# A change to a kernel

A Trainium2 kernel in raw Bass. Each change is traced through the code before it is run; then its result is given, and at the end why.

## The inputs

From the reference program:

~~~python
D_MODEL = 1024
BATCH = 1
SEQ = 256
DEPTH = 2
CHUNK = 64
Q_BLOCK = 128
MLA_HEADS = 8
MLA_NOPE = 64
MLA_ROPE = 32
MLA_V = 64
Q_LORA = 384
KV_LORA = 256
ROPE_THETA = 10000.0
SB_HEADS = 8
SB_DIM = 64
C_HEADS = 16
C_DIM = 64
LEFT_CHUNKS = 8
BAND = (LEFT_CHUNKS + 1) * CHUNK
REL_CLIP = 256
D_FF = -(-8 * D_MODEL // (3 * 256)) * 256
EVEN_IN = Q_LORA + KV_LORA + MLA_ROPE + 3 * SB_HEADS * SB_DIM
MIX_EVEN = MLA_HEADS * MLA_V + SB_HEADS * SB_DIM
MIX_ODD = C_HEADS * C_DIM
N_EVEN = (DEPTH + 1) // 2
N_ODD = DEPTH // 2
RMS_EPS = 1e-6
DEPTH_2 = 1
HEAD_DIM = 64
W_BR = D_MODEL // 2
N_BRANCH = 3
H_A = W_BR // HEAD_DIM
MOBA_BLOCK = 256
MOBA_TOPK = 3
MOBA_QCHUNK = 32
DIL_PAIRS = ((128, 1), (512, 4), (2048, 16))
N_DIL = len(DIL_PAIRS)
H_B = W_BR // HEAD_DIM
DIL_QCHUNK = 64
H_C = W_BR // HEAD_DIM
KV_C = 2
SWA_WINDOW = 128
N_BUCKETS = 32
REL_MAX_DIST = 2048
H_TOT = H_A + N_DIL * H_B + H_C
OFF_A = 0
OFF_B = H_A
OFF_C = H_A + N_DIL * H_B
EPS = 1e-6
def setup_inputs(seed=0):
    out = dict(first_inputs(seed))
    for name, value in second_inputs(seed + 1).items():
        if name != "x":
            out[name + "_2"] = value
    return out
def setup_inputs(seed=0):
    import zlib
    import numpy as np
    out = dict(_drawn_inputs(seed))
    spreads = {}
    factors = {'ev_g_cq': 8.0,
     'ev_g_ckv': 6.355,
     'od_rel_bias': 4.66,
     'ln_g_2': 8.0,
     'qk_g_2': 8.0,
     'sinks_2': 189.834,
     'rel_bias_2': 2.863}
    for name, (base, spread) in spreads.items():
        noise = np.random.default_rng([zlib.crc32(name.encode()), seed]).standard_normal(out[name].shape)
        drawn = base * np.exp(spread * noise) if base else spread * noise
        out[name] = __import__('jax').numpy.asarray(drawn.astype(out[name].dtype))
    for name, factor in factors.items():
        out[name] = (out[name] * factor).astype(out[name].dtype)
    return out
~~~

## The kernel

This version passes the check below. Parts that the changes do not touch are left out, as marked.

~~~python
import math
from contextlib import ExitStack
import numpy as np
import concourse.bass as bass
from concourse import mybir
P = 128
TB = 2
S = TB * P
D = 1024
KT = D // P
FF = 2816
FT = 256
NF = FF // FT
UNIT = 2048
RING = 3
HD = 64
MLA_QK = 96
BR = 512
# ... lines 19 to 22 left out
STICK_TOP = 30.0 * HD ** 0.5
# ... lines 24 to 31 left out
class Ordinals:
    def __init__(self):
# ... lines 34 to 36 left out
        self.pair = 0
        self.turn = 0
        self.bank = 0
# ... lines 40 to 44 left out
def build_program(nc, x, w_in0, g_cq, w_uq, g_ckv, w_ukv, w_out0, w_qkv, rel_band, w_out1, g_mix, g_ffn,
# ... lines 46 to 51 left out
    with ctx:
        def sb(name, shape, dt=f32):
            return ctx.enter_context(nc.sbuf_tensor(name, shape, dt))
        def sem(name):
            return ctx.enter_context(nc.semaphore(name))
        h = sb("h", [P, TB, D])
        uT_hi = sb("uT_hi", [P, KT, S], f32r)
        uT_lo = sb("uT_lo", [P, KT, S], f32r)
        oT_hi = sb("oT_hi", [P, KT, S], f32r)
        oT_lo = sb("oT_lo", [P, KT, S], f32r)
        w_raw = sb("w_raw", [P, RING, UNIT])
        w_hi = sb("w_hi", [P, RING, UNIT], f32r)
        w_lo = sb("w_lo", [P, RING, UNIT], f32r)
        bias = sb("bias", [P, 4, 8, S])
        qkv = sb("qkv", [P, 3, TB, BR])
        qkT = sb("qkT", [P, 4, 512])
        logit = sb("logit", [P, 3, 2, 384])
        prT = sb("prT", [P, 2, 2, 384])
        heads = sb("heads", [P, TB, 40, HD])
        square = sb("square", [P, TB, BR])
        square_flat = square[:, :, :].rearrange("p b c -> p (b c)")
        ident = sb("ident", [P, P])
        m_chunk = sb("m_chunk", [P, S])
# ... lines 75 to 89 left out
        flat_bias = bias[:, :, :, :].rearrange("p a b c -> p (a b c)")
        flat_heads = heads[:, :, :, :].rearrange("p a b c -> p (a b c)")
        flat_qkv = qkv[:, :, :, :].rearrange("p a b c -> p (a b c)")
# ... lines 93 to 99 left out
        keeps = [flat_bias[:, 768 * i:768 * i + 768].rearrange("p (j c) -> p j c", j=2) for i in range(2)]
        sticks = [flat_bias[:, 768 * i:768 * i + 768].rearrange("p (j c) -> p j c", j=2) for i in (2, 3)]
        kT_mla = flat_bias[:, 4352:6400].rearrange("p (t c) -> p t c", t=4)
        k_rot = flat_bias[:, 6400:6464].rearrange("p (b c) -> p b c", b=TB)
        cq = flat_bias[:, 6528:7296].rearrange("p (b c) -> p b c", b=TB)
        ckv = flat_bias[:, 7296:7808].rearrange("p (b c) -> p b c", b=TB)
        q_mla = flat_heads[:, 0:1536].rearrange("p (b n c) -> p b n c", b=TB, c=MLA_QK)
        k_mla = flat_heads[:, 1536:3072].rearrange("p (b n c) -> p b n c", b=TB, c=MLA_QK)
        v_mla = flat_heads[:, 3072:4096].rearrange("p (b c) -> p b c", b=TB)
        swish = flat_bias[:, 2048:5120].rearrange("p (i b c) -> p i b c", i=3, b=TB)
        branch_out = flat_logit[:, 0:1024].rearrange("p (b c) -> p b c", b=TB)
        gain_rows = flat_logit[0:GAIN_ROWS, 0:P]
# ... lines 112 to 117 stand in the diff
        dist_m = flat_heads[0:40, 384:384 + REL]
        acc = [ctx.enter_context(nc.psum_tensor(f"acc{i}", [P, 512], f32)) for i in range(4)]
        pair_ps = ctx.enter_context(nc.psum_tensor("pair_ps", [P, 2, 512], f32))
        turn_ps = ctx.enter_context(nc.psum_tensor("turn_ps", [P, 2, 512], f32))
        qkT_ps, out_ps = acc[2], acc[3][:, :]
        turn_banks = [turn_ps[:, 0, :], turn_ps[:, 1, :]]
# ... lines 124 to 128 left out
        qk_banks = [qkT_ps[:, :]] + acc_banks
# ... lines 130 to 133 left out
        def probs_of(kind, t):
            return mla_probs[t] if kind == "mla" else logit[:, t % 3, :, :]
        def out_bank(kind, t):
            return pair_banks[t % 2] if kind == "mla" or (kind == "band" and t > 3) else out_ps
# ... lines 138 to 163 left out
        qkT_read = sem("qkT_read")
# ... lines 165 to 168 left out
        keep_done = sem("keep_done")
        prT_done = sem("prT_done")
        prT_act = sem("prT_act")
        prT_dve = sem("prT_dve")
        normed = sem("normed")
# ... lines 174 to 179 stand in the diff
        gated = sem("gated")
        gate_exp = sem("gate_exp")
        tab_done = sem("tab_done")
        rel_ready = sem("rel_ready")
        rel_stored = sem("rel_stored")
# ... lines 185 to 190 left out
        def since(e, s, v):
            if isinstance(v, int) and v <= 0:
                return
            e.wait_ge(s, v)
        def key_cols(blk):
            return (slice(0, 128), slice(128, 256)) if blk == 0 else (slice(128, 384), slice(0, 256))
        def back(cols):
            return slice(S - cols.stop, S - cols.start)
        block = ctx.enter_context(nc.Block())
        @block.sync
        def _(sp):
# ... lines 202 to 204 left out
            def load(parts):
                since(sp, lo_done, n.unit - (RING - 1))
# ... lines 207 to 209 left out
            def rows(w, kt0, nkt, cols):
                return w[kt0 * P:(kt0 + nkt) * P, cols].rearrange("(k p) c -> p k c", p=P)
            def view(nkt, width):
                return w_raw[:, n.slot, 0:nkt * width].rearrange("p (k c) -> p k c", k=nkt)
            def chunk_units(w, nkt, cols, width):
                for kt0 in range(0, nkt, 4):
                    m = min(4, nkt - kt0)
                    load([(view(m, width), rows(w, kt0, m, cols))])
            def proj_units(w, order=(0, 2, 4, 6)):
                for kt0 in order:
                    load([(view(2, D), rows(w, kt0, 2, slice(0, D)))])
            def step_units(layer, c):
                for kt0 in (0, 4):
                    v = view(4, 2 * FT)
                    load([(v[:, :, 0:FT], rows(w_gate[layer], kt0, 4, bass.ds(c * FT, FT))),
                          (v[:, :, FT:2 * FT], rows(w_up[layer], kt0, 4, bass.ds(c * FT, FT)))])
# ... lines 226 to 240 left out
            def head_units(w, q0, k_off, half):
                for kt0 in (0, 4):
                    v = view(4, 512)
                    load([(v[:, :, 256 * i:256 * i + 256],
                           rows(w, kt0, 4, bass.ds(q0 + k_off * i + 256 * half, 256))) for i in range(2)])
# ... lines 246 to 273 left out
            for c0 in (6656, 7936):
                chunk_units(w_in2, KT, slice(c0, c0 + 512), 512)
            for i in range(3):
                for half in range(2):
                    c0 = 8448 + D * i + 512 * half
                    chunk_units(w_in2, KT, slice(c0, c0 + 512), 512)
# ... lines 280 to 287 left out
        def _(pool):
# ... lines 289 to 297 left out
            def windows(rows, first, width, count):
                return bass.AP(rows.tensor, first, [[1, P], [width, count], [1, S]])
# ... lines 300 to 316 left out
        def _(pe):
            n = Ordinals()
            n.h, n.fresh, n.late = 0, None, None
            mm, transpose = nc.tensor.matmul, nc.tensor.transpose
# ... lines 321 to 324 left out
            def half_unit(o, x_hi, x_lo, kts, parts, blk, first, last):
# ... lines 326 to 329 left out
                for k, kt in enumerate(kts):
# ... lines 331 to 335 left out
                    done = mm(o, xl, wh[:, k, :], start=False, stop=last and k == len(kts) - 1)
# ... lines 337 to 339 left out
            def chunk_unit(x_hi, x_lo, kts, width, first, last, between=None):
                pe.wait_ge(lo_done, n.unit + 1)
                parts = unit_parts(len(kts), width)
                for blk in range(TB):
                    if between:
                        between(blk)
                    if first:
                        since(pe, acc_read, n.chunk * 2 + (blk - 1))
                    done = half_unit(acc[blk][:, 0:width], x_hi, x_lo, kts, parts, blk, first, last)
                    if blk == 0 and last:
# ... lines 350 to 352 left out
                if last:
# ... lines 354 to 358 left out
            def proj_half(kts, blk, first, last, ahead=0):
# ... lines 360 to 363 left out
                for k, kt in enumerate(kts):
                    xh, xl = oT_hi[:, kt, tokens(blk)], oT_lo[:, kt, tokens(blk)]
                    for i, (xp, wp) in enumerate(((xh, wh), (xh, wl), (xl, wh))):
                        for half in range(2):
                            done = mm(acc[2 * blk + half][:, :], xp, wp[:, k, 512 * half:512 * half + 512],
                                      start=first and k == 0 and i == 0, stop=last and k == 1 and i == 2)
                if blk == 0 and last:
# ... lines 371 to 374 left out
            def proj_unit(kts, first, last):
                for blk in range(TB):
                    proj_half(kts, blk, first, last)
            def turn(tile, nkt, banks):
                for k in range(nkt):
                    for blk in range(TB):
                        c0 = (k % 2) * S + blk * P
                        done = transpose(banks[k // 2][:, c0:c0 + P], tile(k, blk), ident[:, :])
                    if k % 2 or k == nkt - 1:
                        done.then_inc(turned, 1)
                        n.bank = n.bank + 1
            def turn_part(norm, blk, part):
                for kt in range(4 * part, 4 * part + 4):
                    c0 = (kt % 2) * S + blk * P
                    done = transpose(stream_banks[norm][kt // 2][:, c0:c0 + P], h[:, blk, P * kt:P * kt + P], ident[:, :])
                    if blk == 1 and kt % 2:
                        done.then_inc(turned, 1)
            def turn_input():
# ... lines 393 to 395 left out
                n.fresh = n.bank
                n.bank = n.bank + 4
            def closing_unit(kt0, ahead=0, norm=None):
# ... lines 399 to 401 left out
                def piece(blk, half):
                    for k, kt in enumerate((kt0, kt0 + 1)):
                        xh, xl = oT_hi[:, kt, tokens(blk)], oT_lo[:, kt, tokens(blk)]
                        for j, (xp, wp) in enumerate(((xh, wh), (xh, wl), (xl, wh))):
                            done = mm(acc[2 * blk + half][:, :], xp, wp[:, k, 512 * half:512 * half + 512],
# ... lines 407 to 411 left out
                if norm is not None:
# ... lines 413 to 415 left out
                if norm is not None:
# ... lines 417 to 421 left out
                if norm is None:
# ... lines 423 to 429 left out
                n.fresh = n.bank
                n.bank = n.bank + 4
                n.h = added + 4
            def turn_pair(kind, t, banks=(0,)):
                qkT_ps = qk_banks[banks[t % len(banks)]]
                since(pe, qkT_read, n.turn - min(t, len(banks) - 1))
                turn_tokens(t, qkT_ps)
            def turn_tokens(t, bank):
                for i in range(4):
                    src = qkv[:, i // 2, i % 2, P * (t % 4):P * (t % 4) + P]
                    done = transpose(bank[:, P * i:P * i + P], src, ident[:, :])
                done.then_inc(qkT_done, 1)
                n.turn = n.turn + 1
            def turn_heads(tile, t, bank):
                for i in range(4):
                    done = transpose(bank[0:MLA_QK, P * i:P * i + P], tile[:, i % 2, 2 * t + i // 2, :], ident[:, :])
                done.then_inc(qkT_done, 1)
                n.turn = n.turn + 1
            def logits(kind, t, pair0, turn0):
                pe.wait_ge(qkT_read, turn0 + (t + 1))
                since(pe, logit_read, pair0 + t)
                for j in range(2):
                    if kind == "mla":
                        q, k = [tile[0:MLA_QK, t, S * j:S * j + S] for tile in (qkT, kT_mla)]
                    else:
                        q, k = [qkT[HD * j:HD * j + HD, t % 4, S * i:S * i + S] for i in range(2)]
                    mm(pair_ps[:, j, 0:128], q[:, 0:128], k[:, 0:128], start=True, stop=True)
                    done = mm(pair_ps[:, j, 128:384], q[:, 128:256], k, start=True, stop=True)
                done.then_inc(logit_done, 1)
            def turn_probs(kind, t, pair0):
                if kind == "mla" or kind == "band":
# ... lines 461 to 463 left out
                since(pe, prT_act, pair0 + t)
                since(pe, prT_dve, pair0 + t)
                for j in range(2):
                    for i in range(3):
                        done = transpose(turn_ps[:, j, P * i:P * i + P], probs_of(kind, t)[:, j, P * i:P * i + P],
                                         ident[:, :])
                done.then_inc(prT_done, 1)
            def values(kind, t, pair0):
# ... lines 472 to 494 stand in the diff
                if lag <= s < 4 + lag:
                    turn_probs(kind, s - lag, pair0)
                if lag < s:
                    values(kind, s - lag - 1, pair0)
            def group_ready(qk, copied):
                pe.wait_ge(qk_ready, qk)
                pe.wait_ge(acc_read, copied)
# ... lines 502 to 508 stand in the diff
                    for k0 in (0, 4):
                        def between(blk, s=s):
                            if s == 0 and blk == 1:
                                group_ready(qk, copied)
# ... lines 513 to 518 stand in the diff
                        if s == 1:
                            turn_pair(kind, 3)
# ... lines 521 to 526 stand in the diff
                    for step in between[blk]:
                        step()
                chunk_unit(x_hi, x_lo, kts, width, first, last, run)
            def chunk_of(width, *between):
                for i, k0 in enumerate((0, 4)):
                    halves(uT_hi, uT_lo, range(k0, k0 + 4), width, k0 == 0, k0 == 4, between[2 * i:2 * i + 2])
            def output_piece(kt0, i, blk, halves=(0, 1), first=False, last=False):
# ... lines 534 to 537 left out
                for k, kt in enumerate((kt0, kt0 + 1)):
                    xh, xl = oT_hi[:, kt, tokens(blk)], oT_lo[:, kt, tokens(blk)]
                    for j, (xp, wp) in enumerate(((xh, wh), (xh, wl), (xl, wh))):
                        for half in halves:
                            done = mm(acc[2 * blk + half][:, :], xp, wp[:, k, 512 * half:512 * half + 512],
                                      start=first and k == 0 and j == 0, stop=last and k == 1 and j == 2)
                return done
            def band_mixer():
                pair0, turn0, copied = n.pair, n.turn, 2 * n.chunk
                def turned(t, after):
                    def run():
                        pe.wait_ge(acc_read, copied + after)
                        since(pe, qkT_read, turn0 + t)
                        turn_tokens(t, qkT_ps[:, :])
                    return run
                def logs(t):
                    return lambda: logits("band", t, pair0, turn0)
                def probs(t):
                    return lambda: turn_probs("band", t, pair0)
                def vals(t):
                    def run():
                        pe.wait_ge(acc_read, copied + (6 if t < 4 else 12))
# ... lines 560 to 570 left out
                pe.wait_ge(out_read, pair0 + 4)
                pe.wait_ge(qkT_read, turn0 + 8)
# ... lines 573 to 584 left out
                pe.wait_ge(out_read, pair0 + 6)
                output_piece(4, 2, 0)
                output_piece(4, 2, 1).then_inc(unit_used, 1)
                n.pair = pair0 + 8
                pe.wait_ge(out_read, n.pair)
                closing_unit(6, 3, FFN1)
            def first_mixer():
                def distances():
                    pe.wait_ge(consts, CONSTS)
                    pe.wait_ge(gains_set, 2)
                    mm(acc[2][0:40, 0:REL], tabT[:, :], onehot[:, :], start=True, stop=True).then_inc(tab_done, 1)
                def stick_turns(t0, copied):
                    def run():
                        pe.wait_ge(acc_read, copied)
                        if t0 == 0:
                            pe.wait_ge(rel_ready, 1)
                        else:
                            pe.wait_ge(turned_lo, n.bank)
# ... lines 603 to 614 left out
                def turn_cq():
                    pe.wait_ge(acc_read, 4)
                    pe.wait_ge(qkT_read, 2)
                    turn(lambda k, blk: cq[:, blk, P * k:P * k + P], 3, side_banks)
                def turn_ckv():
                    pe.wait_ge(acc_read, 8)
                    pe.wait_ge(qkT_read, 3)
# ... lines 622 to 632 left out
                def turn_mla(tile, t, i):
                    before = {3: 1, 4: 2, 7: 6}
                    if i in before:
                        pe.wait_ge(qkT_read, 4 + before[i])
                    turn_heads(tile, t, mla_banks[i])
                order = (4, 6, 0, 2)
                def turn_probs_and_values(t):
                    if t == 0:
                        pe.wait_ge(logit_read, 8)
                    values("mla", t, 4)
                    turn_probs("mla", t + 1, 4)
                def out_piece(i, blk, halves=(0, 1), first=False, last=False):
                    return output_piece(order[i], i, blk, halves, first, last)
# ... lines 646 to 651 left out
                pe.wait_ge(turned_lo, n.bank - 1)
                halves(oT_hi, oT_lo, range(3), 384, True, True, (none, (sb_values(0),)))
                halves(oT_hi, oT_lo, range(3), 384, True, True, ((sb_probs(2),), (sb_values(1),)))
                pe.wait_ge(turned_lo, n.bank)
# ... lines 656 to 662 left out
                pe.wait_ge(out_read, 4)
                pe.wait_ge(qkT_read, 4 + 3)
                out_piece(0, 1, first=True)
                turn_keys(1)
                logits("mla", 0, 4, 8)
# ... lines 668 to 670 left out
                logits("mla", 1, 4, 8)
                out_piece(1, 0, (0,))
                turn_keys(3)
                logits("mla", 2, 4, 8)
                out_piece(1, 0, (1,))
                pe.wait_ge(qkT_read, 12)
                turn_probs("mla", 0, 4)
                logits("mla", 3, 4, 8)
# ... lines 679 to 681 left out
                pe.wait_ge(out_read, 6)
# ... lines 683 to 685 left out
                values("mla", 3, 4)
                n.pair = 8
                pe.wait_ge(out_read, 8)
                closing_unit(2, 3, FFN0)
            def swiglu(norm):
                n0, b0 = n.written, n.bank
# ... lines 692 to 702 left out
                def turn_hidden(c):
                    pe.wait_ge(u_ready, n0 + c + 1)
                    since(pe, turned_lo, b0 + c)
                    turn(lambda k, blk: hid[:, blk, P * k:P * k + P], 2, turn_banks)
                def down(c, first, last):
                    pe.wait_ge(turned_lo, b0 + c + 1)
                    proj_unit((0, 1), first, last)
# ... lines 710 to 724 left out
                n.written, n.bank = n0 + NF, b0 + NF
                closing_unit(0, norm=norm)
            pe.wait_ge(tables, TABLES)
            transpose(acc[3][:, 0:GAIN_ROWS], gain_rows, ident[0:GAIN_ROWS, 0:GAIN_ROWS])
            transpose(acc[3][0:32, 64:104], tab, ident[0:40, 0:40]).then_inc(tables_T, 1)
# ... lines 730 to 733 left out
            swiglu(LN2)
            project((512, 512, 512))
            u0, c0, p0, t0 = n.unit, n.chunk, n.pair, n.turn
            with pe.Fori(0, 3) as g:
                n.unit, n.chunk, n.pair, n.turn = u0 + g * 6, c0 + g * 3, p0 + g * 4, t0 + g * 4
# ... lines 739 to 745 stand in the diff
                n.written += 1
                pe.wait_ge(u_ready, n.written)
                o = heads[:, :, HEAD0[i]:HEAD0[i] + 8, :].rearrange("p b n d -> p b (n d)")
                turn(lambda k, blk: o[:, blk, P * k:P * k + P], 4, turn_banks)
                for half in range(2):
                    if i or half:
                        chunk(uT_hi, uT_lo, KT, 512)
                    pe.wait_ge(turned_lo, n.bank)
# ... lines 754 to 758 left out
            pe.wait_ge(turned_lo, n.bank)
# ... lines 760 to 763 left out
            pe.wait_ge(turned_lo, n.bank)
# ... lines 765 to 767 left out
        def _(act):
# ... lines 769 to 773 left out
            small = [(ident[:, :], identity),
# ... lines 775 to 780 left out
                     (gain_rows[QK_COL:QK_COL + 6, 0:HD], qk_g), (gain_rows[QK_COL:QK_COL + 6, HD:P], qk_g),
# ... lines 782 to 784 left out
            act.add_instruction(mybir.InstLoadActFuncSet(
                name=nc.get_next_instruction_name(), engine=mybir.EngineType.Activation,
                act_func_set_id=LN_EXP_TABLES, ins=[], outs=[]))
# ... lines 788 to 791 left out
            def round_unit(ahead=2, width=UNIT):
                slot = (n.slot + ahead) % RING
                act.wait_ge(raw_full[slot], raw_target(n, ahead))
                since(act, unit_used, n.unit + ahead - (RING - 1))
                activation(w_hi[:, slot, 0:width], w_raw[:, slot, 0:width], ACT.Copy).then_inc(hi_done, 1)
            def raw_target(n, ahead):
                return n.raw_base + ((n.raw_local + ahead) // RING + 1) * 32
            def slot_step(width=UNIT, ahead_exists=True):
# ... lines 800 to 807 left out
            def split_banks(dst, kt0, nkt, banks, norm=None):
                for k0 in range(0, nkt, 2):
                    m = min(2, nkt - k0)
                    act.wait_ge(turned, n.bank + 1)
                    if norm is None:
                        done = activation(dst[:, kt0 + k0:kt0 + k0 + m, :].rearrange("p k t -> p (k t)"),
                                          banks[k0 // 2][:, 0:m * S], ACT.Copy)
                    else:
                        for k in range(k0, k0 + m):
                            c = GAIN_COL[norm] + k + (kt0 if norm not in (CQ, CKV) else 0)
                            done = activation(dst[:, kt0 + k, :], banks[k0 // 2][:, (k - k0) * S:(k - k0 + 1) * S],
                                              ACT.Copy, scale=gain_T[:, c:c + 1])
                    done.then_inc(turned_hi, 1)
                    n.bank = n.bank + 1
# ... lines 822 to 833 left out
            def stream_norm(norm, gains=None):
                gains = norm if gains is None else gains
                split_banks(uT_hi, 0, 4, stream_banks[gains], gains)
# ... lines 837 to 839 left out
                split_banks(uT_hi, 4, 4, stream_banks[gains][2:], gains)
# ... lines 841 to 861 left out
            def plain(dst, width=512):
                return lambda blk: [(dst(blk), acc[blk][:, 0:width], ACT.Copy, scale_of(blk))]
            def copy_pair(kind, t, pair0, banks=(0,)):
                qkT_ps = qk_banks[banks[t % len(banks)]]
                act.wait_ge(qkT_done, n.turn + 1)
                if kind == "last":
                    activation(qkT[:, t, 0:S], qkT_ps[:, 0:S], ACT.Copy, scale=g_now[:, 0:1])
                    activation(qkT[:, t, S:2 * S], qkT_ps[:, S:2 * S], ACT.Copy,
                               scale=g_now[:, 1:2]).then_inc(qkT_read, 1)
                else:
                    activation(qkT[:, t, :], qkT_ps[:, :], ACT.Copy).then_inc(qkT_read, 1)
                n.turn = n.turn + 1
            def keep_odds(t):
                odds, keep = logit[:, t % 3, :, :], keeps[t % 2]
                act.wait_ge(logit_read, t + 1)
                link(activation(odds, odds, ACT.Exp, scale=HD ** -0.5))
                since(act, prob_done, t - 1)
                link(activation(keep, odds, ACT.Ln, bias=1.0))
                activation(keep, keep, ACT.Exp, scale=-1.0).then_inc(keep_done, 1)
            def exponentiate(kind, t, pair0, head0):
                act.wait_ge(max_done, pair0 + (t + 1) - 4)
                pr = probs_of(kind, t)
                for blk in range(TB):
                    cols = key_cols(blk)[0]
                    for j in range(2):
                        head = slice(2 * (t % 4) + j, 2 * (t % 4) + j + 1)
                        done = activation(pr[:, j, cols], pr[:, j, cols], ACT.Exp,
                                          bias=negmax8[:, blk, head], accum_out=total8[:, blk, head])
                done.then_inc(prob_done, 1)
            def copy_probs(t, pair0):
                act.wait_ge(prT_done, pair0 + (t + 1))
                activation(prT[:, t % 2, 0, :], turn_ps[:, 0, 0:384], ACT.Copy).then_inc(prT_act, 1)
# ... lines 894 to 902 stand in the diff
                    copy_probs(s - 2, pair0)
            def project(chunks, early=0):
                s = 0
                later = None
                for done in chunks:
                    for _ in range(2):
                        if s >= early:
                            slot_step()
                        if later:
                            later()
# ... lines 913 to 924 stand in the diff
                        later()
# ... lines 926 to 936 stand in the diff
                if later:
                    later()
                n.pair = pair0 + 4
            def copy_part(blk, copies):
                copy_block(blk, copies)
                if blk == 1:
                    n.chunk = n.chunk + 1
            def heads_copy(half):
                def run(blk):
                    dst = qkv[:, 0:2, blk, 256 * half:256 * half + 256]
                    copy_part(blk, [(dst, acc[blk][:, :].rearrange("p (i c) -> p i c", i=2), ACT.Copy,
                                     scale_of(blk))])
                return run
            def v_copy(blk):
                copy_part(blk, [(qkv[:, 2, blk, :], acc[blk][:, :], ACT.Copy, scale_of(blk))])
            def turned_copy(dst, bank):
                act.wait_ge(qkT_done, n.turn + 1)
                activation(dst, bank[0:dst.shape[0], :], ACT.Copy).then_inc(qkT_read, 1)
                n.turn = n.turn + 1
            def band_mixer():
                pair0 = n.pair
                def turned(t):
                    turned_copy(qkT[:, t % 4, :], qkT_ps[:, :])
# ... lines 960 to 963 left out
                def outs(t):
                    round_outputs("band", t, pair0, 0)
# ... lines 966 to 989 left out
                outs(0)
# ... lines 991 to 993 left out
                outs(1)
# ... lines 995 to 997 left out
                outs(2)
# ... lines 999 to 1001 left out
                outs(3)
# ... lines 1003 to 1020 left out
                outs(4)
                probs(6)
                slot_step()
                outs(5)
                probs(7)
                outs(6)
                slot_step()
                outs(7)
                n.pair = pair0 + 8
                slot_step()
            def first_mixer():
                def cq_copy(blk):
                    copy_part(blk, [(cq[:, blk, :], acc[blk][:, 0:384], ACT.Copy, scale_of(blk))])
                def ckv_copy(blk):
                    copy_part(blk, [(ckv[:, blk, :], acc[blk][:, 0:256], ACT.Copy, scale_of(blk)),
                                    (k_rot[:, blk, :], acc[blk][:, 256:288], ACT.Copy, scale_of(blk))])
                def uq_copy(i):
                    def run(blk):
                        copy_part(blk, [(q_mla[:, blk, 4 * i:4 * i + 4, :].rearrange("p n c -> p (n c)"),
                                         acc[blk][:, 0:384], ACT.Copy, scale_of(blk))])
                    return run
                def ukv_copy(i):
                    def run(blk):
                        src = acc[blk][:, :].rearrange("p (n c) -> p n c", c=128)
                        copy_part(blk, [(k_mla[:, blk, 4 * i:4 * i + 4, 0:HD], src[:, :, 0:HD], ACT.Copy, scale_of(blk)),
                                        (v_mla[:, blk, 256 * i:256 * i + 256].rearrange("p (n c) -> p n c", c=HD),
                                         src[:, :, HD:128], ACT.Copy, scale_of(blk))])
# ... lines 1048 to 1152 left out
            def head_norm(i):
                since(act, summed, n.sums)
                act.wait_ge(acc_read, n.chunk * 2)
                activation(square[:, :, :], qkv[:, i, :, :], ACT.Square).then_inc(squared, 1)
                n.squares = n.squares + 1
                n.sums = n.sums + 1
            def head_root():
                act.wait_ge(summed, n.sums)
                root_of(stat[:, 0, :], stat[:, 4, :], stat[:, 2, :], HD)
# ... lines 1162 to 1168 left out
            def window_kv():
                since(act, qkT_done, n.turn)
                since(act, out_done, n.used)
                def copies(blk):
                    def four(dst, c0):
                        return (dst.rearrange("p (g r d) -> p g r d", g=2, r=4),
                                acc[blk][:, c0:c0 + 128].rearrange("p (g d) -> p g d", g=2)
                                .unsqueeze(2).broadcast_to([P, 2, 4, HD]), ACT.Copy, scale_of(blk))
                    return [four(qkv[:, 1, blk, :], 0), four(qkv[:, 2, blk, :], 128)]
# ... lines 1178 to 1181 left out
            def swiglu():
                n0, b0 = n.written, n.bank
                def gate(c):
                    act.wait_ge(unit_used, n.unit)
                    since(act, u_ready, n0 + c)
# ... lines 1187 to 1191 left out
                def split_hidden(c):
                    act.wait_ge(turned, b0 + c + 1)
                    activation(oT_hi[:, 0:2, :].rearrange("p k t -> p (k t)"), turn_ps[:, 0, :], ACT.Copy)\
# ... lines 1195 to 1216 left out
                n.written, n.bank = n0 + NF, b0 + NF
# ... lines 1218 to 1222 left out
            activation(gain_T[:, :], acc[3][:, 0:GAIN_ROWS], ACT.Copy).then_inc(gains_set, 1)
            activation(tabT[:, :], acc[3][0:32, 64:104], ACT.Copy).then_inc(gains_set, 1)
# ... lines 1225 to 1229 left out
            for group, row in enumerate((0, 2, 2, 2, 4)):
                done = activation(g_col[:, 2 * group:2 * group + 2], gain_T[:, QK_COL + row:QK_COL + row + 2], ACT.Copy)
# ... lines 1232 to 1251 left out
            n.used = n.pair
            project([copy_and_norm(0), copy_and_norm(1), copy_qkv(2)], early=1)
            u0, c0, p0, t0, local0, base0 = n.unit, n.chunk, n.pair, n.turn, n.raw_local, n.raw_base
            own0, s0, q0, r0 = own[0], n.sums, n.squares, n.roots
            with act.Fori(0, 3) as g:
                n.unit, n.chunk, n.pair, n.turn = u0 + g * 6, c0 + g * 3, p0 + g * 4, t0 + g * 4
# ... lines 1258 to 1260 left out
                project_and_attend([copy_and_norm(0), copy_and_norm(1), copy_qkv(2)], "last", g * 8, g * 2)
            n.unit, n.chunk, n.pair, n.turn = u0 + 18, c0 + 9, p0 + 12, t0 + 12
# ... lines 1263 to 1269 left out
            def swish_gate(i):
                def done():
                    if i == 0:
                        act.wait_ge(max_done, 24)
                        act.wait_ge(summed, n.sums)
                    since(act, swish_done, i)
                    copy_chunk(lambda blk: [(square[:, blk, :], acc[blk][:, :], ACT.Exp, scale_of(blk, -1)),
                                            (swish[:, i, blk, :], acc[blk][:, :], ACT.Copy, scale_of(blk))])
                    sigmoid()
                return done
            def factors(i, lo, hi):
                def run():
                    act.wait_ge(comb_d, i + 1)
                    activation(comb[:, lo:hi, :, :], comb[:, lo:hi, :, :], ACT.Exp).then_inc(comb_a, 1)
                return run
            def gate_exponentials(step):
                since(act, swish_done, 3) if step == 0 else act.wait_ge(gated, step)
                copy_chunk(lambda blk: [(square[:, blk, :], acc[blk][:, :], ACT.Exp, scale_of(blk, -1))])
# ... lines 1288 to 1294 stand in the diff
                    split_banks(oT_hi, 4 * (i % 2), 4, turn_banks)
                for half in range(2):
                    step = 2 * i + half
                    if step:
                        for _ in range(2):
                            slot_step()
                        gate_exponentials(step)
# ... lines 1302 to 1306 left out
                    copy_chunk(lambda blk: [(branch_out[:, blk, :], acc[blk][:, :], ACT.Copy, 1.0)])
# ... lines 1308 to 1312 left out
        def _(dve):
# ... lines 1314 to 1321 left out
            def split_unit(ahead=2, width=UNIT):
# ... lines 1323 to 1326 left out
            def slot_step(width=UNIT, ahead_exists=True):
# ... lines 1328 to 1330 left out
            def split_banks(hi, lo, kt0, nkt, banks, norm=None):
                for k0 in range(0, nkt, 2):
                    m = min(2, nkt - k0)
                    dve.wait_ge(turned_hi, n.bank + 1)
                    if norm is None:
                        a, b = [t[:, kt0 + k0:kt0 + k0 + m, :].rearrange("p k t -> p (k t)") for t in (lo, hi)]
                        done = v.tensor_tensor(a, banks[k0 // 2][:, 0:m * S], b.bitcast(f32), ALU.subtract)
                    else:
                        for k in range(k0, k0 + m):
                            c = GAIN_COL[norm] + k + (kt0 if norm not in (CQ, CKV) else 0)
                            done = v.scalar_tensor_tensor(
                                lo[:, kt0 + k, :], banks[k0 // 2][:, (k - k0) * S:(k - k0 + 1) * S],
                                gain_T[:, c:c + 1], hi[:, kt0 + k, :].bitcast(f32), ALU.mult, ALU.subtract)
                    done.then_inc(turned_lo, 1)
                    n.bank = n.bank + 1
# ... lines 1346 to 1352 left out
            def row_scales(norm, width, times=None):
# ... lines 1354 to 1357 left out
                if times is not None:
# ... lines 1359 to 1390 left out
            def maxima(kind, t, pair0, head0, bias_of):
                pr = probs_of(kind, t)
                dve.wait_ge(logit_done, pair0 + (t + 1))
                since(dve, prT_done, pair0 + max(t - 2, 0) if kind != "mla" else pair0)
                scale = (MLA_QK if kind == "mla" else HD) ** -0.5
                for blk in range(TB):
                    cols, mask_cols = key_cols(blk)
                    done = v.scalar_tensor_tensor(pr[:, :, cols][:, :, ::-1], pair_ps[:, :, cols][:, :, ::-1], scale,
# ... lines 1399 to 1401 left out
                for blk in range(TB):
                    done = v.tensor_reduce(negmax8[:, blk, 2 * (t % 4):2 * (t % 4) + 2], pr[:, :, key_cols(blk)[0]],
                                           op=ALU.max, axis=AX.X, negate=True)
                done.then_inc(max_done, 1)
            def stick_odds(t):
                pr = logit[:, t % 3, :, :]
                dve.wait_ge(logit_done, t + 1)
                since(dve, prT_done, t - 2)
                for blk in range(TB):
                    cols, mask_cols = key_cols(blk)
                    done = v.scalar_tensor_tensor(pr[:, :, cols], pair_ps[:, :, cols], STICK_TOP,
# ... lines 1413 to 1424 left out
            def stick_weights(t):
                pr = logit[:, t % 3, :, :]
                v.tensor_tensor(pr, pr, sticks[t % 2], ALU.mult).then_inc(prob_done, 1)
            def copy_probs(t, pair0):
                dve.wait_ge(prT_done, pair0 + (t + 1))
                v.tensor_copy(prT[:, t % 2, 1, :], turn_ps[:, 1, 0:384]).then_inc(prT_dve, 1)
            def normalise(kind, t, pair0):
                dve.wait_ge(prob_done, pair0 + (t + 1))
                link(v.reciprocal(rtotal[:, t % 2, :, :], total8[:, :, 2 * (t % 4):2 * (t % 4) + 2]))
                for blk in range(TB):
                    for j in range(2):
                        pr = probs_of(kind, t)[:, j, key_cols(blk)[0]]
                        done = v.tensor_scalar_mul(pr, pr, rtotal[:, t % 2, blk, j:j + 1])
                done.then_inc(normed, 1)
            def outputs(kind, t, pair0, kt0):
                dve.wait_ge(out_hi, pair0 + (t + 1))
# ... lines 1441 to 1448 stand in the diff
                    v.tensor_copy(total[:, :, bass.ds(head0, 8)], total8[:, :, :])
            def attention_step(kind, s, pair0, head0, bias_of):
                if s < 4:
# ... lines 1452 to 1459 stand in the diff
                    return bias[:, 2 + t // 4, 2 * (t % 4):2 * (t % 4) + 2, back(cols)]
                def tops(t):
                    maxima("band", t, pair0, None, table)
                def norm(t):
                    normalise("band", t, pair0)
                def probs(t):
                    copy_probs(t, pair0)
                def outs(t):
# ... lines 1468 to 1484 left out
                outs(0)
                probs(2)
                slot_step()
                outs(1)
                probs(3)
                outs(2)
                slot_step()
                outs(3)
# ... lines 1493 to 1506 left out
                outs(4)
                probs(6)
                slot_step()
                outs(5)
                probs(7)
                outs(6)
                slot_step()
                outs(7)
                n.pair = pair0 + 8
# ... lines 1516 to 1521 left out
                    if s in done:
                        done[s]()
            def project_and_attend(units, kind, head0=0, bias_of=None, done={}, prefetch=(UNIT,) * 6, after_unit={}):
                for s in range(6):
                    if s < units:
                        slot_step(prefetch[s])
# ... lines 1528 to 1533 stand in the diff
            def head_sums():
                n.squares = n.squares + 1
                dve.wait_ge(squared, n.squares)
                n.sums = n.sums + 1
                v.tensor_reduce(stat[:, 0, :], square[:, :, :].rearrange("p b (n d) -> p (b n) d", d=HD),
                                op=ALU.add, axis=AX.X).then_inc(summed, 1)
            def head_norm(i):
                def run():
                    dve.wait_ge(summed, n.sums)
                    sharpen(stat[:, 0, :], stat[:, 1, :], stat[:, 2, :], stat[:, 3, :], HD)
                    q = qkv[:, i, :, :].rearrange("p b (n d) -> p (b n) d", d=HD)
                    v.tensor_tensor(q, q, stat[:, 2, :].unsqueeze(2).broadcast_to([P, 16, HD]), ALU.mult)\
                        .then_inc(qk_ready, 1)
                    n.qk = n.qk + 1
                    dve.wait_ge(qk_ready, n.qk)
                return run
            n.sums, n.qk = 0, 0
# ... lines 1551 to 1556 left out
            def first_mixer():
                def key_turns():
                    x = k_rot[:, :, :].unsqueeze(2)
                    def out(t):
                        for blk in range(TB):
                            done = v.tensor_tensor(k_mla[:, blk, :, HD:MLA_QK], x[:, blk, :, :].broadcast_to([P, 8, 32]),
# ... lines 1563 to 1565 left out
                def query_turns():
                    dve.wait_ge(acc_read, 14)
                    x = q_mla[:, :, :, HD:MLA_QK]
# ... lines 1569 to 1616 left out
                maxima("mla", 0, 4, 0, mask)
                maxima("mla", 1, 4, 0, mask)
                normalise("mla", 0, 4)
                maxima("mla", 2, 4, 0, mask)
                normalise("mla", 1, 4)
                copy_probs(0, 4)
                maxima("mla", 3, 4, 0, mask)
                copy_probs(1, 4)
                normalise("mla", 2, 4)
                outputs("mla", 0, 4, 0)
                slot_step()
                copy_probs(2, 4)
                outputs("mla", 1, 4, 0)
                normalise("mla", 3, 4)
                slot_step()
                copy_probs(3, 4)
                outputs("mla", 2, 4, 0)
                outputs("mla", 3, 4, 0)
                n.pair = 8
                n.qk = 1
            def swiglu(norm):
                n0, b0, e0 = n.handed, n.bank, n.exps
                def gate(c):
# ... lines 1640 to 1647 left out
                    since(dve, turned, b0 + c)
# ... lines 1649 to 1712 left out
            def swish_gate(i):
                n.exps += 1
                dve.wait_ge(gate_exp, n.exps)
                v.tensor_tensor(swish[:, i, :, :], swish[:, i, :, :], square[:, :, :], ALU.mult)\
                    .then_inc(swish_done, 1)
# ... lines 1718 to 1720 left out
            project_and_attend(6, "last", 24, table(3), {1: head_sums, 3: lambda: swish_gate(0), 5: window_keys},
                               prefetch=(UNIT, UNIT, 1024, 1024, UNIT, UNIT), after_unit={2: head_norm(0)})
# ... lines 1723 to 1851 left out
~~~

## The check

Each version is built for the chip and then run in the instruction-level simulator with its race detector on. The run must end, and the outputs must be finite and agree with the reference within bounds. A version can fail by a data race, a semaphore race, a deadlock, NaN or inf, wrong values, a read of memory that it has not written, or a refusal by the build. The simulator fills memory that was never written with NaN and refuses most reads of bytes that still belong to an earlier tile.

## Change 1, to the kernel above

~~~diff
--- before.py
+++ after.py
@@ -112,6 +112,8 @@
         tab = flat_logit[0:40, P:P + 32]
         rot_t = flat_heads[:, 4096:4608].rearrange("p (b n c) -> p b n c", b=TB, c=32)
         m_strict = flat_heads[:, 4608:4864]
+        head_outs = [heads[:, i, 32:36, :].rearrange("p n d -> p (n d)") for i in range(2)]
+        window_outs = [flat_bias[:, 5120 + S * i:5120 + S * i + S] for i in range(2)]
         ones = flat_heads[:, 4864:5120]
         onehot = flat_heads[0:32, 1792:1792 + REL]
         rel_f = flat_heads[0:40, 0:REL]
@@ -174,6 +176,8 @@
         out_done = sem("out_done")
         out_hi = sem("out_hi")
         out_read = sem("out_read")
+        out_copied = sem("out_copied")
+        out_turned = sem("out_turned")
         proj_done = sem("proj_done")
         eps_set = sem("eps_set")
         swish_done = sem("swish_done")
@@ -472,23 +476,22 @@
                 pe.wait_ge(prT_act, pair0 + (t + 1))
                 pe.wait_ge(prT_dve, pair0 + (t + 1))
                 bank = out_bank(kind, t)
-                since(pe, out_read, pair0 + t if bank is out_ps else pair0 + t - 1)
-                for j in range(2):
-                    c0 = P * (t % 4) + HD * j
-                    v0, v1 = [(v_mla[:, blk, c0:c0 + HD] if kind == "mla" else qkv[:, 2, blk, c0:c0 + HD])
-                              for blk in range(TB)]
-                    pr = prT[:, t % 2, j, :]
-                    if kind != "last":
-                        o = bank[HD * j:HD * j + HD, 0:S]
-                        mm(o[:, 0:128], v0, pr[:, 0:128], start=True, stop=True)
-                        mm(o[:, 128:256], v0, pr[:, 128:256], start=True, stop=False)
-                        done = mm(o[:, 128:256], v1, pr[:, 256:384], start=False, stop=True)
-                        continue
-                    o0, o1 = bank[:, HD * j:HD * j + HD], bank[:, P + HD * j:P + HD * j + HD]
-                    mm(o0, pr[:, 0:128], v0, start=True, stop=True)
-                    mm(o1, pr[:, 128:256], v0, start=True, stop=False)
-                    done = mm(o1, pr[:, 256:384], v1, start=False, stop=True)
+                if kind != "last":
+                    since(pe, out_read, pair0 + t if bank is out_ps else pair0 + t - 1)
+                for blk in range(TB):
+                    for j in range(2):
+                        c0 = P * (t % 4) + HD * j
+                        v = v_mla[:, blk, c0:c0 + HD] if kind == "mla" else qkv[:, 2, blk, c0:c0 + HD]
+                        done = mm(bank[HD * j:HD * j + HD, P * blk:S], v,
+                                  prT[:, t % 2, j, S * blk:S * blk + S - P * blk],
+                                  start=blk == 0, stop=blk == 1, skip_group_check=True)
                 done.then_inc(out_done, 1)
+            def turn_outputs(t, pair0, outs):
+                pe.wait_ge(out_copied, pair0 + (t + 1) - 16)
+                pe.wait_ge(out_read, pair0 + t)
+                for blk in range(TB):
+                    done = transpose(out_ps[:, S + P * blk:S + P * blk + P], outs[t % 2][:, P * blk:P * blk + P], ident[:, :])
+                done.then_inc(out_turned, 1)
             def attention_step(kind, s, pair0, turn0, lag=1):
                 if s < 4:
                     logits(kind, s, pair0, turn0)
@@ -502,7 +505,7 @@
             def project(widths):
                 for width in widths:
                     chunk(uT_hi, uT_lo, KT, width)
-            def project_and_attend(widths, kind, qk, copied):
+            def project_and_attend(widths, kind, qk, copied, outs=head_outs):
                 pair0, turn0 = n.pair, n.turn
                 s = 0
                 for width in widths:
@@ -513,6 +516,8 @@
                                 turn_pair(kind, 0)
                             if s == 1:
                                 turn_pair(kind, 1 + blk)
+                            if s >= 3 and blk == 1:
+                                turn_outputs(s - 3, pair0, outs)
                             if s == 5 and blk == 1:
                                 attention_step(kind, 5, pair0, turn0)
                         chunk_unit(uT_hi, uT_lo, range(k0, k0 + 4), width, k0 == 0, k0 == 4, between)
@@ -521,6 +526,7 @@
                         if s < 5:
                             attention_step(kind, s, pair0, turn0)
                         s += 1
+                turn_outputs(3, pair0, outs)
                 n.pair = pair0 + 4
             def halves(x_hi, x_lo, kts, width, first, last, between):
                 def run(blk):
@@ -739,7 +745,7 @@
                 project_and_attend((512, 512, 512), "last", g * 2 + 3, g * 6 + 36)
             n.unit, n.chunk, n.pair, n.turn = u0 + 18, c0 + 9, p0 + 12, t0 + 12
             project_and_attend((512, 512, 256), "last", 9, 54)
-            project_and_attend((512, 512, 512), "last", 11, 60)
+            project_and_attend((512, 512, 512), "last", 11, 60, window_outs)
             def merged_tile(kt0):
                 return lambda k, blk: merged[:, blk, P * (kt0 + k):P * (kt0 + k) + P]
             for i in range(3):
@@ -894,9 +900,7 @@
             def round_outputs(kind, t, pair0, kt0):
                 act.wait_ge(out_done, pair0 + (t + 1))
                 activation(oT_hi[:, kt0 + t, :], out_bank(kind, t)[:, 0:S], ACT.Copy).then_inc(out_hi, 1)
-            def attention_step(kind, s, pair0, head0, kt0=None):
-                if kt0 is not None and 3 <= s:
-                    round_outputs(kind, s - 3, pair0, kt0)
+            def attention_step(kind, s, pair0, head0):
                 if 1 <= s < 5:
                     exponentiate(kind, s - 1, pair0, head0)
                 if 2 <= s:
@@ -913,12 +917,17 @@
                         later = None
                         s += 1
                     later = done()
-            def project_and_attend(chunks, kind, head0=0, gains=None, prefetch=(UNIT,) * 6, after={}, kt0=None):
+            def project_and_attend(chunks, kind, head0=0, gains=None, prefetch=(UNIT,) * 6, after={}, outs=head_outs):
                 pair0 = n.pair
+                def copy_outputs(t):
+                    act.wait_ge(out_done, pair0 + (t + 1))
+                    activation(outs[t % 2], out_ps[:, 0:S], ACT.Copy).then_inc(out_copied, 1)
                 if kind == "last":
                     link(activation(g_now[:, :], g_col[:, bass.ds(gains, 2)], ACT.Copy))
                 later = None
                 for s in range(6):
+                    if 3 <= s:
+                        copy_outputs(s - 3)
                     if s < 2 * len(chunks):
                         slot_step(prefetch[s])
                     if later:
@@ -926,11 +935,13 @@
                     later = None
                     for t in ((0,), (1, 2))[s] if s < 2 else ():
                         copy_pair(kind, t, pair0)
-                    attention_step(kind, s, pair0, head0, kt0)
+                    attention_step(kind, s, pair0, head0)
                     if s == 1:
                         copy_pair(kind, 3, pair0)
                     if s % 2 and s < 2 * len(chunks) - 1:
                         later = chunks[s // 2]()
+                    if s == 5:
+                        copy_outputs(3)
                     if s in after:
                         after[s]()
                 later = chunks[-1]()
@@ -1288,7 +1299,7 @@
                 sigmoid()
             project_and_attend([copy_and_norm(0), swish_gate(0), window_kv], "last", 24, 6,
                                prefetch=(UNIT, UNIT, 1024, 1024, UNIT, UNIT))
-            project_and_attend([swish_gate(1), swish_gate(2), lambda: gate_exponentials(0)], "last", 32, 8,
+            project_and_attend([swish_gate(1), swish_gate(2), lambda: gate_exponentials(0)], "last", 32, 8, outs=window_outs,
                                after={3: factors(0, 1, 4), 5: lambda: split_banks(oT_hi, 0, 4, turn_banks)})
             for i in range(3):
                 if i:
@@ -1441,8 +1452,8 @@
                 v.tensor_tensor(oT_lo[:, kt0 + t, :], out_bank(kind, t)[:, 0:S],
                                 oT_hi[:, kt0 + t, :].bitcast(f32), ALU.subtract).then_inc(out_read, 1)
             def token_outputs(t, pair0, head0):
-                dve.wait_ge(out_done, pair0 + (t + 1))
-                o = out_ps[:, 0:S].rearrange("p (b n d) -> p b n d", b=TB, n=2)
+                dve.wait_ge(out_turned, pair0 + (t + 1) - 16)
+                o = out_ps[:, S:2 * S].rearrange("p (b n d) -> p b n d", b=TB, n=2)
                 v.tensor_scalar_mul(heads[:, :, bass.ds(head0 + 2 * t, 2), :], o, 1.0).then_inc(out_read, 1)
                 if t == 3:
                     v.tensor_copy(negmax[:, :, bass.ds(head0, 8)], negmax8[:, :, :])
@@ -1452,8 +1463,6 @@
                     maxima(kind, s, pair0, head0, bias_of)
                 if 1 <= s < 5:
                     copy_probs(s - 1, pair0)
-                if kind == "last" and 2 <= s:
-                    token_outputs(s - 2, pair0, head0)
             def band_mixer():
                 pair0 = n.pair
                 def table(t, cols):
@@ -1528,6 +1537,10 @@
                     if s in after_unit:
                         after_unit[s]()
                     attention_step(kind, s, n.pair, head0, bias_of)
+                    if 3 <= s:
+                        token_outputs(s - 3, n.pair, head0)
+                    if s == 5:
+                        token_outputs(3, n.pair, head0)
                     if s in done:
                         done[s]()
                 n.pair = n.pair + 4
~~~

### Trace

1. The hunks, in order.
- a. New views: `head_outs[i] = heads[:, i, 32:36, :]` (256 floats each) and `window_outs[i]` = `flat_bias` 5120..5376 and 5376..5632.
- b. New semaphores `out_copied` and `out_turned`.
- c. PE `values`: all kinds write head-major into `bank[HD*j:HD*j+HD, ...]` with two matmuls per head. The `out_read` wait is dropped for "last". New `turn_outputs` transposes into `out_ps[:, 256:512]`.
- d. PE `project_and_attend`: new `outs` argument; `turn_outputs(s - 3)` at s = 3, 4, 5 with blk 1, and `turn_outputs(3)` after the loop. The fifth call uses `window_outs`.
- e. ACT: `round_outputs` leaves `attention_step`. New `copy_outputs(t)` copies `out_ps[:, 0:S]` into `outs[t % 2]`, at the top of s = 3, 4, 5 and at the end of s = 5.
- f. DVE: `token_outputs` waits on `out_turned`, reads `out_ps[:, S:2*S]`, and moves to s = 3, 4, 5, with t = 3 at s = 5.

2. New matmul form. Block 0 writes columns 0:256 from `prT[..., 0:256]` with start. Block 1 writes columns 128:256 from `prT[..., 256:384]` without start. `key_cols` puts (q0,k0) at 0:128 and q1 against both key blocks at 128:384, so the sums equal the old three matmuls. Do the two starts clear each other's bits? The Trainium skill page "PSUM — Partial Sum Buffer" states that a first matmul clears bits only in the quadrants it writes. j = 0 writes partitions 0-63 and j = 1 writes 64-127, so they are independent. Both contract over 128 rows, so no second row tile is involved. What `skip_group_check` does is not stated in the Trainium skill.

3. Counter base. `first_mixer` ends at `n.pair = 8` and `band_mixer` adds 8, so the first "last" group has pair0 = 16. The groups have pair0 = 16, 20, 24, 28, 32. `out_copied >= pair0 + t + 1 - 16` gives 1..4 for the first group and 17..20 for the last. ACT increments it four times per group, 20 in all. `out_turned` counts the same way. The constants agree.

4. PE order in one group, with lag 1. `values(s - 2)` runs in `attention_step(s)`:
- s=2: values(0).
- s=3: turn_outputs(0) in `between(1)`, then values(1).
- s=4: turn_outputs(1), then values(2).
- s=5: turn_outputs(2), then values(3) inside `between(1)`.
- After the loop: turn_outputs(3).

5. Does `values(t+1)` overwrite columns 0:256 before ACT copied pair t? `turn_outputs(t)` stands before it and holds `pe.wait_ge(out_copied, pair0 + (t + 1) - 16)`. For values(0) of the next group, `turn_outputs(3)` waited for the copy of pair 3. This overwrite is closed.

6. Does `turn_outputs(t)` overwrite columns 256:512 before DVE read pair t-1? `pe.wait_ge(out_read, pair0 + t)` is met by `token_outputs(t-1)`. ACT's `copy_outputs(t)` reads after `out_done >= pair0+t+1`. The PE touches the bank next only after `out_copied`. These two are ordered.

7. `out_ps` is `acc[3][:, :]`, 512 floats, which is one bank. Is DVE's read of columns 256:512 ordered against the PE write of columns 0:256 that follows? Take pair0 = 16, s = 3:
- PE: `turn_outputs(0)` increments `out_turned` to 1. PE finishes `half_unit` for blk 1, then runs `attention_step(3)`: `logits(3)`, `turn_probs(2)`, `values(1)`.
- `logits(3)` waits for `logit_read >= 19`, which belongs to maxima(2) at DVE step 2.
- `turn_probs(2)` waits for `prT_dve >= 18`, from `copy_probs(1)` at DVE step 2. Its left-out lines 461 to 463 may add a wait on ACT's exponentials of pair 2.
- `values(1)` waits for `prT_act >= 18` and `prT_dve >= 18`. The `out_read` wait is now skipped under `if kind != "last"`.
- DVE at s = 3: `slot_step`, `maxima(3)`, `copy_probs(2)`, then `token_outputs(0)`, which waits only for `out_turned >= 1`.
None of the PE waits before `values(1)` comes from a DVE instruction at or after `token_outputs(0)`.

8. The reverse order. DVE's `copy_probs(2)` waits for `prT_done >= 19`, incremented by `turn_probs(2)`. On the PE, `values(1)` comes directly after those transposes. DVE runs one `tensor_copy` of 384 columns and then `token_outputs(0)`, with no wait on `out_done`. So the four matmuls of `values(1)` write partitions 0-127 of `acc[3]`, while DVE reads partitions 0-127 of the same bank. The same PSUM page states that a TensorE write and a VectorE read on one bank × quadrant collide even at disjoint columns. The pair is unordered in both directions, and it is close in time.

9. ACT against DVE in that bank. `copy_outputs(1)` at the top of ACT s = 4 waits only for `out_done >= 18`. It reads columns 0:256 while DVE may still be in `token_outputs(0)`. Step 7 shows `values(1)` carries no knowledge of `out_read`. ACT's earlier waits in s = 3 are `max_done` for pair 2 and `prT_done` for pair 1, both before that DVE read. Reads by two engines on one bank × quadrant also collide. The pattern repeats at s = 4 (values(2) against token_outputs(1)) and at s = 5 (values(3) against token_outputs(2)), in all five groups.

10. SBUF scratch. `copy_outputs(t+2)` overwrites `outs[t % 2]` after `out_done` for values(t+2). The Trainium skill page "TensorE: Matmul & The Clock Gate" states that matmuls complete in program order, so the transposes of pair t are done by then. Heads 32:36 are written as results only in the fifth group (head0 = 32), which uses `window_outs`. `swish` ends at 5120 and `bias[:, 2]` spans 4096..6144, so `window_outs` lies inside that table slot. Slot 3 starts at 6144 and is untouched. Which table the fifth group reads is in left-out lines.

11. Deadlock. PE at s = 3 needs `out_copied`. ACT issues `copy_outputs(0)` before its `slot_step` at s = 3 and needs values(0) from PE s = 2, which needs ACT's `copy_probs(0)` at s = 2. `turn_outputs(1)` needs DVE's `token_outputs(0)` from DVE step 3, whose needs come from PE step 3. At s = 5, `copy_outputs(3)` follows `copy_probs(3)`, which values(3) needs. No cycle appears in the printed lines.

12. Removed ACT block. `round_outputs` in `attention_step` ran only with `kt0` set, and the printed callers never set it. The transposed layout gives tokens × (j, d) per block, matching `"p (b n d) -> p b n d"`. Operands are fp32 SBUF into PSUM and are legal.

13. Weighing. Values, counts and progress hold. The unordered accesses to bank `acc[3]` in steps 7 to 9 exist on every schedule, because the `out_read` wait was removed for "last". They should be met first at pair0 = 16, s = 3, between `values(1)` and `token_outputs(0)`. The forecast is a PSUM bank conflict reported as a data race.

Verdict before the run: it fails with a data race (chance of passing: 17 in 100).

### Result

The version failed with a data race.

~~~text
PsumBankConflict: PSUM bank conflict (core 0): DVE READ(acc3) and the earlier PE WRITE(acc3) both use PSUM bank 3, partitions 0-31, and nothing orders them: the earlier instruction is PE instruction #3148 and engine DVE is only synchronized with PE instructions through #3145.
Prior Instruction I-2838 :  PE Matmult out=[dt.float32@acc3_set+128:[[512, 64], [1, 128]]] in=[dt.float32@prT_set+1024:[[1536, 128], [1, 128]], dt.float32@qkv_set+2688:[[3072, 128], [1, 64]]] start_tensor_calc=False stop_tensor_calc=True tile_size=(128, 64) tile_position=(0, 0) 
Current Instruction I-6232 : DVE TensorScalarPtr out=[dt.float32@heads_set:R[DVE_tmp_6230][[5120, 128], [2560, 2], [1, 128]]] in=[dt.float32@acc3_set+256:[[512, 128], [1, 256]], 1] op0=AluOpType.mult reverse0=False op1=AluOpType.bypass reverse1=False apply_transpose=False is_tensor_scalar_addr=False is_scalar_tensor_tensor=False is_tensor_tensor_scan=False negate_second_output=False  update:S[out_read]++1
~~~

## Trying a fix

Steps 7 and 8 found it: PE #3148 is the block-1, j=0 matmul of `values(1)`, while DVE I-6232, `token_outputs(0)`, knows PE only through #3145. Restoring `out_read` for "last" orders them and also closes step 9, since `out_done` then follows that read.

~~~diff
--- before.py
+++ after.py
@@ -477,6 +477,5 @@
                 pe.wait_ge(prT_dve, pair0 + (t + 1))
                 bank = out_bank(kind, t)
-                if kind != "last":
-                    since(pe, out_read, pair0 + t if bank is out_ps else pair0 + t - 1)
+                since(pe, out_read, pair0 + t if bank is out_ps else pair0 + t - 1)
                 for blk in range(TB):
                     for j in range(2):
~~~

`values(t)` now follows `token_outputs(t - 1)`, across groups too, because `out_read` still counts one per pair. The new risk is a deadlock, but `token_outputs(0)` needs only `turn_outputs(0)`, `logits(3)` and `turn_probs(2)`, all issued before `values(1)`; later pairs agree. What remains is `window_outs` or `head_outs` overlapping live data in left-out lines, which the first failure could have hidden. A pass is likelier than not. Chance of passing: 77 in 100.

The patched version passed the check.

The run confirms that the order holds in the simulator and the program ends; the patched version was not run on a chip. The patch cures the fault by giving up the overlap of `values(t)` with `token_outputs(t - 1)`. The same wait in `turn_outputs(t)` is now redundant. The forecast's "needs only" is too narrow: `slot_step(prefetch[s])` also precedes `token_outputs(0)`, with its body left out.

## Why change 1 failed

The deciding rule is on the Trainium skill page "PSUM — Partial Sum Buffer": two engines must not use one bank × quadrant unordered, even at disjoint columns. `out_ps` is `acc[3]`, one bank.

In the original kernel `since(pe, out_read, ...)` held `values(t)` behind DVE's previous read, and that read waited on `out_done`. The change replaced the `out_done` wait by one on `out_turned`, which still puts `token_outputs(t)` after `values(t)`. It removed the `out_read` wait for "last", and that removal is the fault.

By the same page, a chip raises `PSUM_COLLISION` and can return wrong reads when the accesses overlap in time (not run).

The trace in hindsight. Steps 7 and 8 decided it and hold: no PE wait before `values(1)` follows `token_outputs(0)`, and DVE's last link to the PE is `prT_done >= 19`.

Step 7 left open what `turn_probs` waits for in left-out lines. The message shows that those waits do not order this pair. Step 3's pair0 = 16 rested on left-out calls; the printed `max_done, 24` fits pair0 = 28 for the fourth group.

Step 10 left open which table the fifth group reads, and step 2 left `skip_group_check` open. The patched version keeps `window_outs` and that argument and passes, so neither does harm in the simulator. The pass does not show which table is read or what the argument does. Step 9's conflict of ACT with DVE was not reported by a run. Its list of ACT's waits at s = 3 is incomplete: ACT also runs `copy_outputs(0)`, which waits for `out_done`, then `slot_step` and `chunks[1]()`, whose waits are partly in left-out lines.

To carry over. When a change puts a second stage's data in unused columns of a PSUM bank, or drops a wait because the columns are now disjoint, list every engine's access to that bank × quadrant and find a semaphore chain for each cross-engine pair. Disjoint columns do not replace the wait.
